# A change to a kernel

A Trainium2 kernel in Tile for eight cores. Each change is traced through the code before it is run; then its result is given, and at the end why.

## The inputs

From the reference program:

~~~python
D_MODEL = 1024
BATCH = 1
SEQ = 256
DEPTH = 2
HG_HEADS = 4
HG_DK = 64
HG_DV = 64
HG_CHUNK = 64
MLA_HEADS = 4
MLA_Q_RANK = 256
MLA_KV_RANK = 128
MLA_NOPE = 64
MLA_ROPE = 32
MLA_V = 64
MLA_QK = MLA_NOPE + MLA_ROPE
ROPE_BASE = 10000.0
CONV_CH = 256
CONV_K = 31
SB_HEADS = 4
SB_HEAD_DIM = 64
N_BRANCH = 4
BRANCH_W = 256
D_FF = 2816
FFN_CONV_K = 3
ATTN_BLOCK = 128
EPS = 1e-6
IN_COLS = (HG_HEADS * HG_DK, HG_HEADS * HG_DK, HG_HEADS * HG_DV, HG_HEADS * HG_DV,
           MLA_Q_RANK, MLA_KV_RANK, MLA_ROPE,
           2 * CONV_CH,
           SB_HEADS * SB_HEAD_DIM, SB_HEADS * SB_HEAD_DIM, SB_HEADS * SB_HEAD_DIM,
           N_BRANCH * D_MODEL)
D_IN = 4 * 256 + 256 + 128 + 32 + 512 + 3 * 256 + 4 * 1024
kernel_name = "hybrid_gated_parallel_mixer_block"
F32 = jnp.float32
_drawn_inputs = setup_float32
def setup_float32(seed: int = 0) -> dict:
    key = jax.random.key(0)
    ks = jax.random.split(key, 24)
    def nrm(k, shape, scale):
        return jax.random.normal(k, shape, F32) * scale
    def gain(k, shape):
        return 1.0 + 0.1 * jax.random.normal(k, shape, F32)
    res_scale = (2.0 * DEPTH) ** -0.5
    L = DEPTH
    return {
        "x": nrm(ks[0], (BATCH, SEQ, D_MODEL), 1.0),
        "g_mix": gain(ks[1], (L, D_MODEL)),
        "w_in": nrm(ks[2], (L, D_MODEL, D_IN), D_MODEL ** -0.5),
        "lb_logits": nrm(ks[3], (L, HG_HEADS * HG_DK), 0.5),
        "g_hg_out": gain(ks[4], (L, HG_DV)),
        "g_q_lat": gain(ks[5], (L, MLA_Q_RANK)),
        "w_uq": nrm(ks[6], (L, MLA_Q_RANK, MLA_HEADS * MLA_QK), MLA_Q_RANK ** -0.5),
        "g_kv_lat": gain(ks[7], (L, MLA_KV_RANK)),
        "w_ukv": nrm(ks[8], (L, MLA_KV_RANK, MLA_HEADS * (MLA_NOPE + MLA_V)), MLA_KV_RANK ** -0.5),
        "g_qk_q": gain(ks[9], (L, MLA_QK)),
        "g_qk_k": gain(ks[10], (L, MLA_QK)),
        "conv_w": nrm(ks[11], (L, CONV_K, CONV_CH), CONV_K ** -0.5),
        "conv_b": nrm(ks[12], (L, CONV_CH), 0.02),
        "conv_ln_g": gain(ks[13], (L, CONV_CH)),
        "conv_ln_b": nrm(ks[14], (L, CONV_CH), 0.02),
        "w_branch": nrm(ks[15], (L, N_BRANCH, BRANCH_W, D_MODEL), BRANCH_W ** -0.5),
        "w_out": nrm(ks[16], (L, D_MODEL, D_MODEL), D_MODEL ** -0.5 * res_scale),
        "g_ffn": gain(ks[17], (L, D_MODEL)),
        "w_up": nrm(ks[18], (L, D_MODEL, 2 * D_FF), D_MODEL ** -0.5),
        "ffn_conv_w": nrm(ks[19], (L, FFN_CONV_K, 2 * D_FF), FFN_CONV_K ** -0.5),
        "ffn_conv_b": nrm(ks[20], (L, 2 * D_FF), 0.02),
        "w_down": nrm(ks[21], (L, D_FF, D_MODEL), D_FF ** -0.5 * res_scale),
    }
def setup_float32(seed=0):
    import zlib
    import numpy as np
    out = dict(_drawn_inputs(seed))
    spreads = {}
    factors = {'lb_logits': 42.143,
     'g_q_lat': 7.816,
     'g_kv_lat': 4.979,
     'g_qk_q': 7.784,
     'g_qk_k': 7.972,
     'conv_b': 5.632,
     'conv_ln_b': 8.0,
     'ffn_conv_b': 5.069}
    for name, (base, spread) in spreads.items():
        noise = np.random.default_rng([zlib.crc32(name.encode()), seed]).standard_normal(out[name].shape)
        drawn = base * np.exp(spread * noise) if base else spread * noise
        out[name] = __import__('jax').numpy.asarray(drawn.astype(out[name].dtype))
    for name, factor in factors.items():
        out[name] = (out[name] * factor).astype(out[name].dtype)
    return out
def setup_inputs():
    return {k: jnp.asarray(v).astype(jnp.bfloat16) for k, v in setup_float32(0).items()}
~~~

## The kernel

This version passes the check below. Parts that the changes do not touch are left out, as marked.

~~~python
import contextlib
import ml_dtypes
import numpy as np
import concourse.bass as bass
import concourse.tile as tile
from concourse import mybir
BF = mybir.dt.bfloat16
F32 = mybir.dt.float32
F16 = mybir.dt.float16
ALU = mybir.AluOpType
ACT = mybir.ActivationFunctionType
AX = mybir.AxisListType
GROUPS = [list(range(8))]
EPS = 1e-6
S = 256
# ... lines 16 to 21 left out
def _tables():
# ... lines 23 to 34 left out
    for l in range(1, 8):
        H = 1 << (l - 1)
        low = [x for x in range(128) if (x // H) % 2 == 0]
        a = np.arange(64)
        same = (a[:, None] // H) == (a[None, :] // H)
# ... lines 40 to 46 left out
def kernel(tc, ins, outs):
# ... lines 48 to 53 left out
    V, T_, Ac, G = nc.vector, nc.tensor, nc.scalar, nc.gpsimd
    MAN = {mybir.EngineType.PE, mybir.EngineType.DVE, mybir.EngineType.Activation, mybir.EngineType.Pool}
    def bc(ap, n, axis=1):
        sh = list(ap.shape)
        return ap.unsqueeze(axis).to_broadcast(sh[:axis] + [n] + sh[axis:])
    flat = lambda ap: ap.rearrange("p a b -> p (a b)")
# ... lines 60 to 65 left out
    ):
        cur = {}
        @contextlib.contextmanager
        def psum(name, a, m, t):
            with tc.psum_pool(name=name, bufs=1) as pool:
                old = dict(cur)
                cur.update(pool=pool, a=a, m=m, t=t)
                yield
                cur.update(old)
        def ps(shape, dt=F32, tag="a"):
            return cur["pool"].tile(shape, dt, tag=tag, bufs=cur[tag], name="ps_" + tag)
# ... lines 77 to 89 left out
        xtm = wk.tile([128, 2, 1024], BF, name="xtm")
        tI = wt.tile([128, 128], F32, name="tI")
        idf = tI[:]
# ... lines 93 to 96 left out
        rowC = wt.tile([31, 2, 256], BF, name="rowC")
# ... lines 98 to 100 left out
        onesb = wt.tile([128, 256], BF, name="onesb")
# ... lines 102 to 128 left out
        def cols(l, c0, off, n, hold=None):
            d = dma(out=W[l]["wp"][:, :, c0:c0 + n], in_=win[l, :, bass.ds(off, n)].rearrange("(k p) c -> p k c", p=128))
            if hold is not None:
                dep(d, hold)
            return d
        def gate_tiles(l):
            w = W[l]
            w["gl"] = wt.tile([128, 8, 4, 128], BF, name=f"wgl{l}", tag="wgl")
            w["br"] = wt.tile([128, 8, 128], BF, name=f"wbr{l}", tag="wbr")
            w["out"] = wt.tile([128, 8, 128], BF, name=f"wout{l}", tag="wout")
        def load_gl(l, hold=None):
            for n in range(4):
                d = dma(out=W[l]["gl"][:, :, n, :], in_=win[l, :, bass.ds(pid * 128 + (C_GL + 1024 * n), 128)].rearrange("(k p) c -> p k c", p=128))
                if hold is not None:
# ... lines 143 to 147 left out
        def load_rest(l, ld):
            w = W[l]
            ld(w["br"][:], ins["w_branch"][l, :, :, bass.ds(pid * 128, 128)].rearrange("n (k p) c -> p (n k) c", p=128))
# ... lines 151 to 163 left out
        idb = wt.tile([128, 128], BF, name="idb")
        V.tensor_copy(idb[:], idf)
        onesf = wt.tile([128, 128], F32, name="onesf")
        V.memset(onesf[:], 1.0)
        idh = wt.tile([128, 128], F16, name="idh")
        G.tensor_copy(idh[:], idf)
        id2 = wt.tile([128, 128], F32, name="id2")
        G.tensor_scalar(id2[:], idf, 2.0, None, ALU.mult)
        powc = wt.tile([128, 8], F32, name="powc")
        G.memset(powc[:, 0:6], -0.5)
        G.memset(powc[:, 6:8], 0.5)
        xT = [ex.tile([128, 8, S], BF, name=f"xT{i}") for i in range(2)]
        ub = wt.tile([128, 6, 2 + S], BF, name="ub")
        G.memset(ub[:, :, 0:2], 0.0)
        rb = wt.tile([128, S], F32, name="rb")
        xown = wk.tile([128, 2, 128], BF, name="xown")
        def warm(n):
            pd = ps([128, S], F32, tag="t")
            for _ in range(n):
                T_.matmul(pd[:], onesb[:, 0:128], onesb[:], start=True, stop=True)
        colp = wt.tile([128, 8], F32, name="colp")
        ssx = wk.tile([128, 2], F32, name="ssx")
        junk = wk.tile([128, 1024], BF, name="junk")
# ... lines 187 to 214 stand in the diff
            for m in range(3):
                nc.tensor.transpose(pt[0:FT[m], m, 0:7], rowF[:, l, 128 * m:128 * m + FT[m]], idb[0:7, 0:7])
            fwf = wt.tile([128, 3, 7], F32, name=f"fwf{l}")
            nc.scalar.copy(fwf[:, 0:2, :], pt[:, 0:2, 0:7])
            nc.scalar.copy(fwf[0:96, 2, :], pt[0:96, 2, 0:7])
            w["fwf"] = fwf
        def prep_dg(l):
# ... lines 222 to 224 left out
            for m in range(3):
                n = FT[m]
                for i in range(6):
                    sc, o_ = fwf[0:n, m, i:i + 1], dg[0:n, m, i, 0:n]
                    if i in (2, 5):
                        Ac.activation(o_, idb[0:n, 0:n], ACT.Copy, scale=sc)
                    else:
                        V.tensor_scalar(o_, idb[0:n, 0:n], sc, None, ALU.mult)
            w["dg"] = dg
        def keep_warm(rhs, ident, n):
            pd = ps([128, S], F32, tag="t")
            for _ in range(n):
                nc.tensor.matmul(pd[:], ident, rhs, start=True, stop=True)
# ... lines 238 to 245 left out
        def send_x(pn, xold, g, dst, sname):
# ... lines 247 to 250 left out
            xs = ex.tile([128, S], BF, name="xs_" + sname)
            nc.vector.scalar_tensor_tensor(xs[:], pn[:], gh[:], xg[:], ALU.mult, ALU.add)
            x = wk.tile([128, S], F32, name="x_" + sname)
            nc.vector.scalar_tensor_tensor(x[:], pn[:], 0.5, xold[:], ALU.mult, ALU.add)
            sq = wk.tile([128, S], BF, name="xsq", bufs=2)
            nc.scalar.activation(sq[:], x[:], ACT.Square)
# ... lines 257 to 263 stand in the diff
            with tc.collective(replica_groups=GROUPS, shared_outs=[dst, ssa[:]], sems=2) as cc:
                r0, r1 = cc.sems
                inc0 = cc.remote_dma_broadcast_einops(dst, xs[:], remote_sem=r0, repeat="R p f -> S p R f")
                inc1 = cc.remote_dma_broadcast_einops(ssa[:], sss[:], remote_sem=r1, repeat="R p f -> S p R f")
                cc.wait_inc(r0, inc0, acquire=[dst])
                cc.wait_inc(r1, inc1, acquire=[ssa[:]])
            return x, ssa[:]
        def stats_a(sst):
            if len(sst.shape) == 3:
                ss = wk.tile([128, 2], F32, name="ss2", bufs=2)
                V.tensor_reduce(ss[:], sst.rearrange("p r f -> p f r"), AX.X, ALU.add)
                sst = ss[:]
            st = wk.tile([128, 2, 2], F32, name="stc", bufs=2)
            V.tensor_scalar(st[:, :, 1], sst, 1.0 / 1024, EPS, ALU.mult, ALU.add)
            i2 = G.tensor_tensor(st[:, :, 0], st[:, :, 1], powc[:, 0:2], ALU.pow)
            dgr = wk.tile([128, 2, 128], F32, name="dgr")
            return st, dgr, i2
        def stats_d(st, dgr):
            for j in range(2):
                V.tensor_scalar(dgr[:, j, :], idf, st[:, j, 0:1], None, ALU.mult)
        def stats_b(dgr):
# ... lines 285 to 287 left out
            Ac.copy(rb[:], prb[:])
# ... lines 289 to 292 left out
        HALF = lambda h: slice(64 * h, 64 * h + 64)
        PER = [dict() for _ in range(4)]
        def cproj(dst, w, c0, X, k_list, first, last):
            for i, k in enumerate(k_list):
                T_.matmul(dst, w[:, k % 8, c0:c0 + 128], X(k), start=(first and i == 0), stop=(last and i == len(k_list) - 1))
        def arm_mla(l, X, sst, ys, gates, hold, here):
            P_ = PER[0]
            w = W[l]["wp"]
            d = dma(out=w[:, :, 0:416], in_=win[l, :, C_CQ:C_CQ + 416].rearrange("(k p) c -> p k c", p=128))
            if hold is not None:
                dep(d, hold)
            if l == 0:
# ... lines 305 to 309 left out
                P_["msk"] = wt.tile([128, 128], BF, name="t_mla")
                tq = wt.tile([128, S], F32, name="t_rq")
                dma(out=P_["ukv"][:, 0], in_=ins["w_ukv"][0, :, bass.ds(par * 256, 256)])
                def ld_uq(ll):
                    for m in range(2):
                        dma(out=uqx[:, ll, m, :, 0:96], in_=ins["w_uq"][ll, 128 * m:128 * m + 128, bass.ds(par * 192, 192)].rearrange("p (h c) -> p h c", h=2))
                ld_uq(0)
                dma(out=flat(P_["csk"][:]), in_=tabs[2][:, :])
                dma(out=tq[:], in_=tabs[4][:, :])
                dma(out=P_["msk"][:], in_=tabs[0][:, :])
                load_gl(0)
                dma(out=P_["ukv"][:, 1], in_=ins["w_ukv"][1, :, bass.ds(par * 256, 256)])
                ld_uq(1)
            msk, csk = P_["msk"], P_["csk"][:].rearrange("p j (a f) -> p j a f", a=2)
            v2 = lambda ap: ap.rearrange("p (a b) -> p a b", a=2)
            if l == 1:
# ... lines 326 to 332 stand in the diff
                pkv = ps([128, S], F32, tag="m")
# ... lines 334 to 341 stand in the diff
                def mkr(k):
                    for j in range(2):
                        T_.matmul(pkr[:, j, :], xf_(k)[:, 128 * j:128 * j + 128], w[:, k % 8, 384:416], start=(k == 0 and j == 0), stop=(k == last and j == 1))
                def mq(m, k):
                    T_.matmul(pqs_[m][:], w[:, k % 8, 128 * m:128 * m + 128], xf_(k), start=(k == 0), stop=(k == last))
                if l == 0:
# ... lines 348 to 350 left out
                    T_.transpose(ptl[:, 0:6], rowL[:], idb[0:6, 0:6])
                    T_.transpose(ptl[:, 6:8], rowQ[:], idb[0:2, 0:2])
                    T_.transpose(ptl[:, 8:10], rowK[:], idb[0:2, 0:2])
                    V.tensor_copy(colL[:], ptl[:, 0:6])
# ... lines 355 to 373 stand in the diff
                    G.tensor_scalar(gkr[:], gkb[:], R96, None, ALU.mult)
                    xs2 = lambda ap: ap.rearrange("p (x f) -> p x f", x=2)
                    for ll in range(2):
                        G.tensor_tensor(gk[:, ll, :, 0, :], csk[:, :, 0, :], bc(gkr[:, ll, :], 2), ALU.mult)
                        for j in range(2):
                            G.tensor_tensor(xs2(gk[:, ll, j, 1, :]), xs2(csk[:, j, 1, :]), xs2(gkr[:, ll, :])[:, ::-1, :], ALU.mult)
                        if ll == 0:
                            sw = lambda l2: [G.tensor_copy(uqx[:, l2, :, :, 96 + 16 * b:112 + 16 * b].rearrange("p m h c -> p (m h) c"), uqx[:, l2, :, :, 80 - 16 * b:96 - 16 * b].rearrange("p m h c -> p (m h) c")) for b in range(2)]
                            sw(0)
                if l == 0:
                    st, dgr, _ = stats_a(sst)
# ... lines 385 to 389 left out
                lo = range(8, last + 1) if l == 0 else range(8)
                for k in lo:
                    mkv(k)
                for k in lo:
                    mkr(k)
                for k in lo:
                    mq(0, k)
# ... lines 397 to 404 left out
                V.scalar_tensor_tensor(cL[:, KV], pkv[:], gkv, cT[:, KV], ALU.mult, ALU.subtract)
                Ac.copy(kr[:], pkr[:])
                krs = wk.tile([128, 2, 32], F32, name="krs")
                for j in range(2):
                    Ac.activation(krs[:, j, :], pkr[:, j, :], ACT.Square, accum_out=sm[:, 4 + j:5 + j])
                Ac.activation(cs[:, KV], pkv[:], ACT.Square)
                rpk = wk.tile([128, 2, 2, 32], F32, name="rpk")
                krx = kr[:].rearrange("p j (x f) -> p j x f", x=2)
                G.tensor_tensor(rpk[:, 0], kr[:], gk[:, :, 0, :], ALU.mult)
                G.tensor_tensor(rpk[:, 1].rearrange("p j (x f) -> p j x f", x=2), krx[:, :, ::-1, :], gk[:, :, 1, :].rearrange("p j (x f) -> p j x f", x=2), ALU.mult)
                kre = wk.tile([128, 2, 32], F32, name="kre")
                G.tensor_tensor(kre[:], rpk[:, 0], rpk[:, 1], ALU.add)
                V.scalar_tensor_tensor(sm[:, 0:2], v_, 96 * EPS, sm[:, 4:6], ALU.mult, ALU.add)
                V.tensor_tensor(sm[:, 0:2], sm[:, 0:2], sm[:, 2:4], ALU.mult)
                pst = ps([128, 8], F32, tag="t")
                for j in range(2):
                    T_.matmul(pst[:, j:j + 1], cs[:, 512 + 128 * j:640 + 128 * j], onesb[:, 0:1], start=True, stop=True)
# ... lines 422 to 426 left out
                for k in lo:
                    mq(1, k)
                gates(0, [0])
                gql = lambda m: colL[:, 2 * l + m:2 * l + m + 1]
                M = lambda m: slice(256 * m, 256 * m + 256)
                Ac.activation(cT[:, M(0)], pqs_[0][:], ACT.Copy, scale=gql(0))
                Ac.activation(cs[:, M(0)], pqs_[0][:], ACT.Square)
                dk = wk.tile([128, 6], F32, name="dk")
                rk6 = wk.tile([128, 8], F32, name="rk6")
                V.scalar_tensor_tensor(dk[:, 4:6], pst[:, 0:2], 1.0 / 128, sm[:, 12:14], ALU.mult, ALU.add)
                V.tensor_tensor(sm[:, 6:8], sm[:, 0:2], dk[:, 4:6], ALU.mult)
                G.tensor_tensor(dk[:, 4:6], dk[:, 4:6], sm[:, 2:4], ALU.mult)
# ... lines 439 to 495 left out
                gates(0, [1])
# ... lines 497 to 500 left out
                pe = wk.tile([128, 2, 384], F16, name="pe")
                pT = wk.tile([128, 2, 384], F16, name="pT")
                pscs = []
                for h in range(2):
                    psc = ps([128, 384], F32, tag="m" if h else "a")
                    T_.matmul(psc[:, 0:128], idb[:], msk[:], start=True, stop=False)
                    T_.matmul(psc[:, 256:384], idb[:], msk[:], start=False, stop=False)
# ... lines 508 to 512 left out
                for h in range(2):
                    for j in range(2):
                        V.reduce_max(mx[:, 0, h, j:j + 1], pscs[h][:, SEG[j]], axis=AX.X)
                    V.scalar_tensor_tensor(mx[:, 1, h, :], mx[:, 0, h, :], -1.0, rq[:].rearrange("p (j h) -> p h j", h=2)[:, h, :], ALU.mult, ALU.mult)
                    for j in range(2):
                        Ac.activation(pe[:, h, SEG[j]], pscs[h][:, SEG[j]], ACT.Exp, scale=rq[:, 2 * j + h:2 * j + h + 1], bias=mx[:, 1, h, j:j + 1], accum_out=mx[:, 2, h, j:j + 1])
                ptp = [None, None]
                gates(0, [2, 3])
                gates(1, [0, 1, 2])
                for h in range(2):
# ... lines 523 to 525 left out
                    ptp[h] = ps([128, 384], F16, tag="t")
# ... lines 527 to 529 left out
                    (V.tensor_copy if h else Ac.copy)(pT[:, h, :], ptp[h][:])
                pom = ps([128, S], F32, tag="a")
                for h in range(2):
                    T_.matmul(pom[HALF(h), :], vm[:, 0, h, :], pT[:, h, 0:256], start=True, stop=False)
                    T_.matmul(pom[HALF(h), 128:256], vm[:, 1, h, :], pT[:, h, 256:384], start=False, stop=True)
                Ac.copy(ys[:], pom[:])
                gates(1, [3])
        def arm_hgrn(l, X, sst, ys, gates, hold, here):
            P_ = PER[1]
# ... lines 539 to 541 left out
            if l == 0:
                P_["tab"] = wt.tile([128, NH], BF, name="t_hg")
                dma(out=P_["tab"][:], in_=tabs[3][:, :])
                P_["gho"] = wt.tile([128, 2, 64], BF, name="gho")
                sd(out=P_["gho"][:], in_=ins["g_hg_out"][:, :].partition_broadcast(128))
# ... lines 547 to 549 left out
            msk = P_["tab"][:, 0:448].rearrange("p (a b) -> p a b", a=7)
            perm = P_["tab"][:, 448:896].rearrange("p (a b) -> p a b", a=7)
            hmask = P_["tab"][:, 896:898]
            Xf = lambda k: X[:, k, :]
            if l == 1:
                load_late(here)
            with tc.manual_schedule(engines=MAN), tc.sbuf_pool(name=f"hgrn{l}", bufs=1) as wk, psum(f"phgrn{l}", 2, 2, 2):
                if l == 0:
                    x_prep()
                st, dgr, _ = stats_a(sst)
# ... lines 560 to 566 stand in the diff
                ptv = ps([128, 2, 256], F32, tag="m")
                for j in range(2):
                    for k in range(8):
                        T_.matmul(ptv[:, j, :], X[:, k, 128 * j:128 * j + 128], w[:, k, 256:512], start=(k == 0), stop=(k == 7))
                rh = wk.tile([128, 2], F32, name="rh")
                V.tensor_scalar(rh[:], st[:, :, 0], 0.5, None, ALU.mult)
                th = wk.tile([128, S], F32, name="th")
                V.tensor_tensor(th[:], pf, rb[:], ALU.mult)
                Ac.activation(th[:], th[:], ACT.Tanh, scale=0.5)
                hh = wk.tile([128, S], F32, name="hh")
                V.scalar_tensor_tensor(hh[:], pqh, 0.5, rb[:], ALU.mult, ALU.mult)
# ... lines 578 to 585 stand in the diff
                    V.tensor_scalar(f, th[:], 0.5, 0.5, ALU.mult, ALU.add)
                else:
                    V.tensor_scalar(f, th[:], lb[:, 5:6], lb[:, 4:5], ALU.mult, ALU.add)
                Ac.activation(QK[:, 0, :], f, ACT.Copy, scale=-1.0, bias=1.0)
                V.scalar_tensor_tensor(QK[:, 1, :], tq[:], 1.0, hh[:], ALU.add, ALU.mult)
                vv = wk.tile([128, 2, 128], BF, name="h_vv")
                tg = wk.tile([128, 2, 128], F32, name="tg")
# ... lines 593 to 606 stand in the diff
                    tp = (tots[-1] if tots else f).rearrange("p (b t) -> p b t", t=2)
                    tots.append(tot[:, lv - 1, 0:128 >> (lv - 1)])
                    G.tensor_tensor(tots[-1], tp[:, :, 0], tp[:, :, 1], ALU.mult)
                for lv in range(1, 9):
                    H = 1 << (lv - 1)
                    nb = 128 // H
                    halves = [[S + H, 2], [2 * H, nb], [1, H]]
                    V.tensor_tensor(KQ[:, lv - 1].rearrange("p c (b h) -> p c b h", h=H), at(QK[:], 0, halves), at(PB[:], 0, halves), ALU.mult)
                    if lv < 8:
                        V.tensor_tensor(at(PB[:], 0, halves), at(PB[:], 0, halves), at(tv, 1, [[-1, 2], [2, nb], [0, H]]), ALU.mult)
                        tv = tots[lv - 1]
                    if lv == 1:
                        vp = wk.tile([128, 2, 7, 64], BF, name="vp")
                        for j in range(2):
                            pvp = ps([128, 7, 64], F32, tag="t")
                            for i in range(7):
# ... lines 623 to 643 stand in the diff
                            T_.matmul(pdg[:, j, :], qk[:, 128 * j:128 * j + 128], hmask, start=True, stop=True)
                        dg4 = wk.tile([128, 2, 2], F32, name="dg4")
                        Ac.copy(dg4[:], pdg[:])
                        dgA = wk.tile([128, 2, 2, 128], BF, name="dgA")
# ... lines 648 to 661 stand in the diff
                    G.tensor_scalar(rgho[:, j, :], P_["gho"][:, l, :], rh[:, j:j + 1], None, ALU.mult)
                G.tensor_tensor(sg2[:].rearrange("p (j h) v -> p j h v", j=2), sg[:].rearrange("p j (h v) -> p j h v", h=2), bc(rgho[:], 2, 2), ALU.mult)
                if l == 0:
                    ptl = ps([128, 2], BF, tag="t")
                    T_.transpose(ptl[:], P_["lbr"][:], idb[0:2, 0:2])
                    lb = wt.tile([128, 6], F32, name="lb")
                    V.tensor_copy(lb[:, 0:2], ptl[:])
                    V.tensor_tensor(lb[:, 2:3], lb[:, 1:2], lb[:, 0:1], ALU.subtract)
                    Ac.activation(lb[:, 3:4], lb[:, 2:3], ACT.Tanh, scale=0.5)
# ... lines 671 to 683 stand in the diff
                for h in range(2):
                    T_.matmul(oT[HALF(h), 128:256], vv[:, 0, HALF(h)], a8[:, h, :], start=False, stop=True)
# ... lines 686 to 692 stand in the diff
                ot = wk.tile([128, 2, 4], F32, name="ot")
                V.tensor_scalar(ot[:, 0, :], flat(poss[:]), 1.0 / 64, EPS, ALU.mult, ALU.add)
                G.tensor_tensor(ot[:, 1, :], ot[:, 0, :], powc[:, 0:4], ALU.pow)
                gs = wk.tile([128, 4, 64], BF, name="gs")
                V.tensor_tensor(gs[:], sg2[:], bc(ot[:, 1, :], 64, 2), ALU.mult)
                pgT = ps([128, S], BF, tag="t")
                for j in range(2):
                    T_.transpose(pgT[:, 128 * j:128 * j + 128], gs[:, 2 * j:2 * j + 2, :].rearrange("p h v -> p (h v)"), idb[:])
                V.tensor_tensor(ys[:], oS[:], pgT[:], ALU.mult)
                if l == 0:
                    gates(1, [1, 2, 3])
        def arm_sb(l, X, sst, ys, gates, hold, here):
            P_ = PER[2]
# ... lines 706 to 708 left out
            if l == 0:
# ... lines 710 to 713 left out
                G.memset(P_["zer"][:], 0.0)
# ... lines 715 to 718 left out
            with tc.manual_schedule(engines=MAN), tc.sbuf_pool(name=f"sb{l}", bufs=1) as wk, psum(f"psb{l}", 2, 2, 2):
                if l == 0:
                    x_prep()
                st, dgr, _ = stats_a(sst)
                stats_d(st, dgr)
                pkq = [ps([128, S], F32, tag="a") for _ in range(2)]
                cproj(pkq[0][:], w, 0, lambda k: X[:, k, :], range(8), True, True)
                stats_b(dgr)
                cproj(pkq[1][:], w, 128, lambda k: X[:, k, :], range(8), True, True)
# ... lines 728 to 730 left out
                Ac.copy(sqT[:], pkq[1][:])
# ... lines 732 to 740 left out
                G.memset(Pw[:, :, 128:129], 1.0)
                G.memset(Pw[:, :, 385:386], 1.0)
                pzs = []
                for h in range(2):
                    pz = ps([128, 384], F32, tag="m")
                    for j in range(2):
                        T_.matmul(pz[:, SEG[j]], sqT[HALF(h), 128 * j:128 * j + 128], skT[HALF(h), 0:128 * (j + 1)], start=True, stop=True)
                    for j in range(2):
                        Ac.activation(tz[:, h, SEG[j]], pz[:, SEG[j]], ACT.Tanh, scale=r16[:, j:j + 1])
                ptv = ps([128, 2, 128], F32, tag="a")
                for j in range(2):
                    for k in range(8):
                        T_.matmul(ptv[:, j, :], X[:, k, 128 * j:128 * j + 128], w[:, k, 256:384], start=(k == 0), stop=(k == 7))
                for j in range(2):
                    Ac.activation(vv[:, j, :], ptv[:, j, :], ACT.Copy, scale=st[:, j, 0:1])
                gates(0)
                gates(1, [0])
                for h in range(2):
                    V.scalar_tensor_tensor(bm[:, h, :], tz[:, h, :], 1.0, tab[:], ALU.add, ALU.mult)
                    Ac.activation(um[:, h, :], bm[:, h, :], ACT.Copy, scale=-1.0, bias=1.0)
                for h in range(2):
                    V.tensor_tensor_scan(Pw[:, h, 129:385][:, ::-1], um[:, h, 128:384][:, ::-1], zer[:, 0:256], 1.0, ALU.mult, ALU.add)
                    V.tensor_tensor_scan(Pw[:, h, 0:128][:, ::-1], um[:, h, 0:128][:, ::-1], zer[:, 0:128], 1.0, ALU.mult, ALU.add)
                    V.tensor_tensor(ww[:, h, 0:128], bm[:, h, 0:128], Pw[:, h, 1:129], ALU.mult)
                    V.tensor_tensor(ww[:, h, 128:384], bm[:, h, 128:384], Pw[:, h, 130:386], ALU.mult)
                    ptw = ps([128, 384], BF, tag="t")
                    for b in range(3):
                        T_.transpose(ptw[:, 128 * b:128 * b + 128], ww[:, h, 128 * b:128 * b + 128], idb[:])
                    Ac.copy(wT[:, h, :], ptw[:])
                pos_ = ps([128, S], F32, tag="a")
                for h in range(2):
                    T_.matmul(pos_[HALF(h), :], vv[:, 0, HALF(h)], wT[:, h, 0:256], start=True, stop=False)
                    T_.matmul(pos_[HALF(h), 128:256], vv[:, 1, HALF(h)], wT[:, h, 256:384], start=False, stop=True)
                Ac.copy(ys[:], pos_[:])
                gates(1, [1, 2, 3])
        def arm_conv(l, X, sst, ys, gates, hold, here):
            P_ = PER[3]
            w = W[l]["wp"]
            for i in range(2):
                d = dma(out=w[:, 4 * i:4 * i + 4, :], in_=win[l, 512 * i:512 * i + 512, C_CU:C_CU + 512].rearrange("(k p) c -> p k c", p=128))
                if hold is not None and i == 0:
                    dep(d, hold)
            if l == 0:
                P_["cb"] = wt.tile([1, 2, 256], BF, name="cb")
                sd(out=P_["cb"][:], in_=ins["conv_b"][:, :].unsqueeze(0))
# ... lines 786 to 790 left out
                G.memset(P_["u"][:], 0.0)
                cw0 = cw[:, 0]
            u = P_["u"]
            if l == 1:
# ... lines 795 to 803 stand in the diff
                    stats_b(dgr)
                    build_taps(0, cw0, 8, 16, G)
# ... lines 806 to 854 stand in the diff
                V.bn_aggr(mv[:, 0:2], bs[:])
                V.tensor_scalar(mv[:, 2:3], mv[:, 1:2], 1e-5, None, ALU.add)
                G.tensor_tensor(mv[:, 3:4], mv[:, 2:3], powc[:, 0:1], ALU.pow)
                xn = wk.tile([128, 256], F32, name="xn")
                V.scalar_tensor_tensor(xn[:], pcf, mv[:, 0:1], cln[:, 0, l, :], ALU.subtract, ALU.mult)
                V.scalar_tensor_tensor(xn[:], xn[:], mv[:, 3:4], cln[:, 1, l, :], ALU.mult, ALU.add)
# ... lines 861 to 863 left out
                V.scalar_tensor_tensor(yc[:], tn[:], 1.0, xn[:], ALU.add, ALU.mult)
                ptc = ps([128, 2, 128], BF, tag="t")
                for m in range(2):
                    T_.transpose(ptc[:, m, :], yc[:, 128 * m:128 * m + 128], idb[:])
                Ac.copy(ys[:], flat(ptc[:]))
        cdg = [wt.tile([128, 2, 31, 128], BF, name=f"cdg{i}") for i in range(2)]
        cw1 = cw[:, 1]
        def build_taps(ll, cw, lo, hi, eng):
            for e in range(lo, hi):
                m, tap = e // 31, e % 31
                sc, o_ = cw[:, m, tap:tap + 1], cdg[ll][:, m, tap, :]
                if eng is Ac:
                    Ac.activation(o_, idb[:], ACT.Copy, scale=sc)
                else:
                    eng.tensor_scalar(o_, idb[:], sc, None, ALU.mult)
        sst = ssx[:]
        xr = None
        hold = None
        for l in range(2):
            w = W[l]
            X = xT[0]
            ys = ex.tile([128, S], F16, name="ys", bufs=1)
            pool_g, pool_b = contextlib.ExitStack(), contextlib.ExitStack()
            pool_g.enter_context(psum(f"pg{l}", 2, 0, 0))
            pgt_ = [ps([128, 4, S], BF) for _ in range(2)]
            if l == 0:
                xps.extend(t[:] for t in pgt_)
            pgs = [flat(t[:]).bitcast(F32).rearrange("p (n t) -> p n t", n=2) for t in pgt_]
            def gate_mm(n2, parts=range(4)):
                for part in parts:
                    n = part // 2
                    for k in range(4 * (part % 2), 4 * (part % 2) + 4):
                        T_.matmul(pgs[n2][:, n, :], w["gl"][:, k, 2 * n2 + n, :], X[:, k, :], start=(k == 0), stop=(k == 7))
            gate_tiles(l)
            br_tiles(l)
            here = None
            if l == 1:
                load_gl(1, hold)
                here = Ac.copy(ssc[:], flat(sst))
# ... lines 903 to 916 stand in the diff
                load_rest(0, ld)
            pool_b.enter_context(psum(f"pb{l}", 2, 2, 2))
            man = contextlib.ExitStack()
            man.enter_context(tc.manual_schedule(engines={mybir.EngineType.PE, mybir.EngineType.DVE, mybir.EngineType.Activation}))
            ye = ex.tile([128, 8, S], F16, name="ye", bufs=1)
            allgather(ye[:], ys[:])
            tgl = wk.tile([128, 4, S], F32, name="tgl")
            def gate_out(n2):
                tg_ = tgl[:, 2 * n2:2 * n2 + 2, :]
                V.tensor_tensor(tg_, pgs[n2], bc(rb[:], 2), ALU.mult)
                Ac.activation(tg_, tg_, ACT.Tanh, scale=0.5)
            gate_out(0)
            gate_out(1)
            if l == 0:
                xr = wk.tile([128, S], F32, name="xr")
                pt = ps([128, 256], BF, tag="t")
                for j in range(2):
                    T_.transpose(pt[:, 128 * j:128 * j + 128], xown[:, j, :], idb[:])
                Ac.copy(xr[:], pt[:])
                colc = wt.tile([128, 3], F32, name="colc")
                ptc_ = ps([128, 3], BF, tag="t")
                T_.transpose(ptc_[:], rowA[:], idb[0:3, 0:3])
# ... lines 939 to 951 stand in the diff
                T_.matmul(pm_[:], idh[:], mg[:, br, :], start=(br == 0), stop=(br == 3))
            ms = ex.tile([128, S], F16, name="ms", bufs=1)
            Ac.copy(ms[:], pm_[:])
            keep_warm(ms[:], idh[:], 10)
            prep_dg(l)
            me = ex.tile([128, 8, S], F16, name="me", bufs=1)
# ... lines 958 to 961 left out
            xm, sst = send_x(px, xr, colc[:, l:l + 1], xT[1][:], f"m{l}")
# ... lines 963 to 968 left out
            X2 = xT[1]
# ... lines 970 to 972 left out
            pool_f.enter_context(psum(f"pf{l}", 4, 2, 2))
# ... lines 974 to 977 left out
            for m in range(3):
# ... lines 979 to 986 left out
                nc.vector.tensor_tensor(ub[0:n, 2 * m:2 * m + 2, 2:2 + S], pus[m][0:n], bc(rb[0:n], 2), ALU.mult)
            def conv(m):
                n = FT[m]
                pcv = ps([128, 2, S], F32, tag="m")
                for h in (1, 0):
                    for tap in range(3):
                        nc.tensor.matmul(pcv[0:n, h, :], w["dg"][0:n, m, 3 * h + tap, 0:n], ub[0:n, 2 * m + h, tap:tap + S], start=(tap == 0), stop=(tap == 2 and h == 0))
                    if h == 1:
                        nc.tensor.matmul(pcv[0:n, 1, :], fbg[:, l, 128 * m:128 * m + n], onesb[0:1, :], start=False, stop=True)
                tf = wk.tile([128, S], F32, name="tf", bufs=2)
                nc.scalar.activation(tf[0:n], pcv[0:n, 1, :], ACT.Tanh, scale=0.5)
                sf = wk.tile([128, S], F32, name="sf", bufs=2)
                nc.vector.scalar_tensor_tensor(sf[0:n], tf[0:n], 1.0, pcv[0:n, 1, :], ALU.add, ALU.mult)
                nc.vector.scalar_tensor_tensor(hid[0:n, m, :], pcv[0:n, 0, :], fwf[0:n, m, 6:7], sf[0:n], ALU.add, ALU.mult)
            conv(0)
            conv(1)
            pds = [ps([128, 2, S], F32) for _ in range(4)]
# ... lines 1004 to 1011 left out
            for d2 in range(4):
                (nc.scalar.copy if d2 % 2 else nc.vector.tensor_copy)(ai[:, 2 * d2:2 * d2 + 2, :], pds[d2][:])
            keep_warm(ai[:, 7, :], idb[:], 20)
            ao = ex.tile([128, 8, S], BF, name="ao", tag="ye", bufs=1)
# ... lines 1016 to 1037 left out
~~~

## The check

Each version is built for the chip and then run in the instruction-level simulator with its race detector on. The run must end, and the outputs must be finite and agree with the reference within bounds. A version can fail by a data race, a semaphore race, a deadlock, NaN or inf, wrong values, a read of memory that it has not written, or a refusal by the build. The simulator fills memory that was never written with NaN and refuses most reads of bytes that still belong to an earlier tile. Tile gives a tile its slot at its first write; tiles of one tag take their slots in the order in which the code first writes them, while other ready work may be reordered; a deadlock over slots is found when the kernel is built.

## Change 1, to the kernel above

~~~diff
--- before.py
+++ after.py
@@ -187,28 +187,35 @@
         tdum = wk.tile([128, 1], F32, name="tdum")
         Ac.activation(tdum[:], onesf[:, 0:1], ACT.Tanh)
         xps = []
-        def x_prep():
-            for j in range(2):
-                for k in range(8):
-                    T_.transpose(xps[k // 4][:, k % 4, 128 * j:128 * j + 128], xtm[:, j, 128 * k:128 * k + 128], idb[:])
-                Ac.activation(junk[:], xtm[:, j, :], ACT.Square, accum_out=ssx[:, j:j + 1])
-            for k in range(8):
-                pt = xps[k // 4][:, k % 4, :]
-                if k == 6:
-                    Ac.activation(xT[0][:, k, :], pt[:], ACT.Copy, scale=colp[:, k:k + 1])
-                else:
-                    V.tensor_scalar(xT[0][:, k, :], pt[:], colp[:, k:k + 1], None, ALU.mult)
-        with psum("p0", 2, 2, 2):
-            warm(3)
+        def x_prep(lo=None):
             ptc_ = ps([128, 8], BF, tag="t")
             T_.transpose(ptc_[:], rowG[:], idb[0:8, 0:8])
             V.tensor_copy(colp[:], ptc_[:])
-            ptw = ps([128, 2, 2, 32], BF, tag="m")
-            for ll in range(2):
-                for m in range(2):
-                    T_.transpose(ptw[:, ll, m, 0:31], rowC[:, ll, 128 * m:128 * m + 128], idb[0:31, 0:31])
-            cw = wt.tile([128, 2, 2, 31], F32, name="cw")
-            V.tensor_copy(cw[:], ptw[:, :, :, 0:31])
+            for j in (1, 0):
+                for k in range(8):
+                    T_.transpose(xps[k // 4][:, k % 4, 128 * j:128 * j + 128], xtm[:, j, 128 * k:128 * k + 128], idb[:])
+            sq = lambda: [Ac.activation(junk[:], xtm[:, j, :], ACT.Square, accum_out=ssx[:, j:j + 1]) for j in (1, 0)]
+            if lo is None:
+                sq()
+            X = xT[0]
+            for k in range(8):
+                pt = xps[k // 4][:, k % 4, :]
+                if k >= 4:
+                    Ac.activation(X[:, k, :], pt, ACT.Copy, scale=colp[:, k:k + 1])
+                else:
+                    V.tensor_scalar(X[:, k, :], pt, colp[:, k:k + 1], None, ALU.mult)
+            if lo is not None:
+                for k in range(8):
+                    V.scalar_tensor_tensor(lo[:, k, :], xps[k // 4][:, k % 4, :], colp[:, k:k + 1], X[:, k, :], ALU.mult, ALU.subtract)
+                sq()
+        with psum("p0", 2, 2, 2):
+            warm(3)
+        cw = wt.tile([128, 2, 2, 31], F32, name="cw")
+        def conv_cols(ll):
+            ptw = ps([128, 2, 32], BF, tag="t")
+            for m in range(2):
+                T_.transpose(ptw[:, m, 0:31], rowC[:, ll, 128 * m:128 * m + 128], idb[0:31, 0:31])
+            V.tensor_copy(cw[:, ll], ptw[:, :, 0:31])
         def prep_ffn(l):
             w = W[l]
             pt = ps([128, 3, 8], BF, tag="t")
@@ -257,7 +264,7 @@
             pss = ps([128, 2], F32, tag="t")
             for j in range(2):
                 nc.tensor.matmul(pss[:, j:j + 1], sq[:, 128 * j:128 * j + 128], onesb[:, 0:1], start=True, stop=True)
-            keep_warm(sq[:], idb[:], 8)
+            keep_warm(sq[:], idb[:], 8 if sname[0] == 'm' else 2)
             sss = ex.tile([128, 2], F32, name="sss_" + sname)
             nc.vector.tensor_copy(sss[:], pss[:])
             ssa = ex.tile([128, 8, 2], F32, name="ssa_" + sname)
@@ -326,7 +333,8 @@
                 load_late(here)
             with tc.manual_schedule(engines=MAN), tc.sbuf_pool(name=f"mla{l}", bufs=1) as wk, psum(f"pmla{l}", 2, 2, 2):
                 if l == 0:
-                    x_prep()
+                    xlo = wk.tile([128, 8, S], BF, name="xlo")
+                    x_prep(xlo)
                 if l == 1:
                     warm(6)
                     st, dgr, _ = stats_a(sst)
@@ -334,8 +342,6 @@
                 pkr = ps([128, 2, 32], F32, tag="m")
                 pqs_ = [ps([128, S], F32, tag="a") for _ in range(2)]
                 last = 15 if l == 0 else 7
-                if l == 0:
-                    xlo = wk.tile([128, 8, S], BF, name="xlo")
                 xf_ = lambda k: X[:, k, :] if k < 8 else xlo[:, k - 8, :]
                 def mkv(k):
                     T_.matmul(pkv[:], w[:, k % 8, 256:384], xf_(k), start=(k == 0), stop=(k == last))
@@ -355,19 +361,10 @@
                     V.tensor_copy(colG[:, 0:2], ptl[:, 6:8])
                     V.tensor_tensor(colG[:, 2:4], colG[:, 0:2], ptl[:, 8:10], ALU.mult)
                     for k in range(8):
-                        pt = ps([128, 256], BF, tag="t")
-                        for j in range(2):
-                            T_.transpose(pt[:, 128 * j:128 * j + 128], xtm[:, j, 128 * k:128 * k + 128], idb[:])
-                        V.scalar_tensor_tensor(xlo[:, k, :], pt[:], colp[:, k:k + 1], X[:, k, :], ALU.mult, ALU.subtract)
-                        if k >= 1:
-                            mkv(k - 1)
-                            mq(0, k - 1)
-                            mkr(k - 1)
-                            mq(1, k - 1)
-                    mkv(7)
-                    mq(0, 7)
-                    mkr(7)
-                    mq(1, 7)
+                        mkv(k)
+                        mq(0, k)
+                        mkr(k)
+                        mq(1, k)
                     QT = P_["QT"] = wt.tile([128, 2, S], F32, name="QT")
                     gk = P_["gk"] = wt.tile([128, 2, 2, 2, 32], F32, name="gk")
                     gkr = wt.tile([128, 2, 32], F32, name="gkr")
@@ -560,7 +557,7 @@
                 stats_d(st, dgr)
                 pf, pqh = [ps([128, S], F32, tag="a")[:] for _ in range(2)]
                 if l == 1:
-                    warm(4)
+                    warm(6)
                 cproj(pf, w, 0, Xf, range(8), True, True)
                 stats_b(dgr)
                 cproj(pqh, w, 128, Xf, range(8), True, True)
@@ -578,8 +575,8 @@
                 tq = wk.tile([128, S], F32, name="tq")
                 Ac.activation(tq[:], hh[:], ACT.Tanh)
                 lb = P_.get("lb")
-                PB = wk.tile([128, 2, S], F32, name="PB")
-                QK = wk.tile([128, 2, S], F32, name="QK")
+                PB = wk.tile([128, 2, S], F16, name="PB")
+                QK = wk.tile([128, 2, S], F16, name="QK")
                 G.memset(PB[:, 0, :], 1.0)
                 f = PB[:, 1, :]
                 if l == 0:
@@ -593,14 +590,13 @@
                 for j in range(2):
                     Ac.activation(vv[:, j, :], ptv[:, j, 0:128], ACT.Copy, scale=st[:, j, 0:1])
                     Ac.activation(tg[:, j, :], ptv[:, j, 128:256], ACT.Tanh, scale=rh[:, j:j + 1])
-                tot = wk.tile([128, 7, 128], F32, name="tot")
+                tot = wk.tile([128, 7, 128], F16, name="tot")
                 KQ = wk.tile([128, 8, 2, 128], BF, name="KQ")
                 def lu(ap, H):
                     v = ap.rearrange("p (b t h) -> p b t h", t=2, h=H)
                     return v[:, :, 0, :], v[:, :, 1, :]
                 def at(ap, off, dims):
                     return bass.AP(tensor=ap.tensor, offset=ap.offset + off, ap=[ap.ap[0]] + dims)
-                pAs = {}
                 tv = f
                 tots = []
                 for lv in range(1, 8):
@@ -623,21 +619,27 @@
                                 for h in range(2):
                                     T_.matmul(pvp[HALF(h), i, :], perm[:, i, :], vv[:, j, HALF(h)], start=True, stop=True)
                             Ac.copy(vp[:, j], pvp[:])
-                        pAs = [ps([128, 7, 64], F32, tag=t_) for t_ in "am"]
+                        pA4 = ps([128, 2, 4, 64], F32, tag="a")
+                        pA7 = ps([128, 2, 3, 64], F32, tag="m")
+                        am = wk.tile([128, 2, 7, 64], BF, name="am")
+                        amr = wk.tile([128, 2, 4, 64], BF, name="amr")
                     if lv < 8:
                         for j in range(2):
                             for h in range(2):
-                                T_.matmul(pAs[j][HALF(h), lv - 1, :], KQ[HALF(h), lv - 1, 0, 64 * j:64 * j + 64], KQ[HALF(h), lv - 1, 1, 64 * j:64 * j + 64], start=True, stop=True)
+                                T_.matmul(pA4[HALF(h), j, lv - 1, :] if lv < 5 else pA7[HALF(h), j, lv - 5, :], KQ[HALF(h), lv - 1, 0, 64 * j:64 * j + 64], KQ[HALF(h), lv - 1, 1, 64 * j:64 * j + 64], start=True, stop=True)
                     else:
-                        pA8 = [ps([128, 128], F32, tag=t_) for t_ in "at"]
+                        pA8 = ps([128, 2, 128], F32, tag="t")
                         for h in range(2):
-                            T_.matmul(pA8[h][:], KQ[HALF(h), 7, 0, :], KQ[HALF(h), 7, 1, :], start=True, stop=True)
+                            T_.matmul(pA8[:, h, :], KQ[HALF(h), 7, 0, :], KQ[HALF(h), 7, 1, :], start=True, stop=True)
                     if lv == 3:
                         qk = wk.tile([128, S], BF, name="qk")
                         G.tensor_tensor(qk[:], QK[:, 1, :], QK[:, 0, :], ALU.mult)
                     q_ = lv - 1 if l == 1 else lv - 4
                     if 0 <= q_ < 8:
                         gates(q_ // 4, [q_ % 4])
+                    if lv == 4:
+                        Ac.copy(amr[:], pA4[:])
+                        G.tensor_tensor(am[:, :, 0:4], amr[:], bc(msk[:, 0:4], 2), ALU.mult)
                     if lv == 5:
                         pdg = ps([128, 2, 2], F32, tag="t")
                         for j in range(2):
@@ -648,14 +650,11 @@
                         for j in range(2):
                             for h in range(2):
                                 Ac.activation(dgA[:, j, h, :], idb[:], ACT.Copy, scale=dg4[:, j, h:h + 1])
-                am = wk.tile([128, 2, 7, 64], BF, name="am")
-                for j in range(2):
-                    V.tensor_tensor(am[:, j], pAs[j][:], msk, ALU.mult)
+                V.tensor_tensor(am[:, :, 4:7], pA7[:], bc(msk[:, 4:7], 2), ALU.mult)
+                a8 = wk.tile([128, 2, 128], BF, name="a8")
+                Ac.copy(a8[:], pA8[:])
                 sg = wk.tile([128, 2, 128], F32, name="sg")
                 V.scalar_tensor_tensor(sg[:], tg[:], 1.0, ptv[:, :, 128:256], ALU.add, ALU.mult)
-                a8 = wk.tile([128, 2, 128], BF, name="a8")
-                for h in range(2):
-                    Ac.copy(a8[:, h, :], pA8[h][:])
                 sg2 = wk.tile([128, 4, 64], F32, name="sg2")
                 rgho = wk.tile([128, 2, 64], F32, name="rgho")
                 for j in range(2):
@@ -671,13 +670,13 @@
                     V.tensor_scalar(lb[:, 4:5], lb[:, 3:4], 0.25, 0.75, ALU.mult, ALU.add)
                     V.tensor_scalar(lb[:, 5:6], lb[:, 3:4], -0.25, 0.25, ALU.mult, ALU.add)
                     P_["lb"] = lb
-                oT = ps([128, S], F32, tag="m")
+                oT = ps([128, S], F32, tag="a")
                 for h in range(2):
                     for j in range(2):
                         T_.matmul(oT[HALF(h), 128 * j:128 * j + 128], vv[:, j, HALF(h)], dgA[:, j, h, :], start=(j == 0), stop=False)
-                for j in range(2):
-                    for lv in range(1, 8):
-                        H = 1 << (lv - 1)
+                for lv in range(1, 8):
+                    H = 1 << (lv - 1)
+                    for j in range(2):
                         for h in range(2):
                             o_ = lu(oT[HALF(h), 128 * j:128 * j + 128], H)[1]
                             T_.matmul(o_, vp[HALF(h), j, lv - 1, :], am[HALF(h), j, lv - 1, :], start=False, stop=False)
@@ -686,7 +685,7 @@
                 osq = wk.tile([128, S], BF, name="osq")
                 Ac.activation(osq[:], oT[:], ACT.Square)
                 oS = wk.tile([128, S], F32, name="oS")
-                V.tensor_copy(oS[:], oT[:])
+                Ac.copy(oS[:], oT[:])
                 poss = ps([128, 2, 2], F32, tag="t")
                 for j in range(2):
                     T_.matmul(poss[:, j, :], osq[:, 128 * j:128 * j + 128], hmask, start=True, stop=True)
@@ -795,9 +794,10 @@
                 load_late(here)
             with tc.manual_schedule(engines=MAN), tc.sbuf_pool(name=f"conv{l}", bufs=1) as wk, psum(f"pconv{l}", 2, 2, 2):
                 if l == 0:
+                    x_prep()
+                    conv_cols(0)
                     build_taps(0, cw0, 0, 8, V)
                     build_taps(0, cw0, 40, 44, Ac)
-                    x_prep()
                 st, dgr, _ = stats_a(sst)
                 stats_d(st, dgr)
                 if l == 0:
@@ -806,49 +806,42 @@
                     build_taps(0, cw0, 16, 30, V)
                     build_taps(0, cw0, 44, 50, Ac)
                 Xw = lambda k: X[:, k, bass.ds(par * 96, 160)]
-                pgt = ps([128, 2, 160], F32, tag="a")
-                if l == 1:
-                    warm(4)
-                for m in range(2):
-                    cproj(pgt[:, m, :], w, 256 + 128 * m, Xw, range(8), True, True)
+                pga = [ps([128, 2, 160], F32, tag="a") for _ in range(2)]
                 if l == 1:
                     stats_b(dgr)
-                pa = ps([128, 2, 160], F32, tag="a")
                 for m in range(2):
-                    cproj(pa[:, m, :], w, 128 * m, Xw, range(8), True, True)
+                    for g in (1, 0):
+                        cproj(pga[m][:, g, :], w, 256 * g + 128 * m, Xw, range(8), True, True)
                 rbw = wk.tile([128, 160], F32, name="rbw")
                 V.tensor_scalar(rbw[:], rb[:, bass.ds(par * 96, 160)], 0.5, None, ALU.mult)
                 cg = wk.tile([128, 2, 160], F32, name="cg")
                 ca = wk.tile([128, 2, 160], F32, name="ca")
                 for m in range(2):
-                    V.tensor_tensor(cg[:, m], pgt[:, m, :], rbw[:], ALU.mult)
+                    V.tensor_tensor(cg[:, m], pga[m][:, 1, :], rbw[:], ALU.mult)
                     Ac.activation(cg[:, m], cg[:, m], ACT.Tanh)
+                    V.tensor_tensor(ca[:, m], pga[m][:, 0, :], rbw[:], ALU.mult)
                 for m in range(2):
-                    V.tensor_tensor(ca[:, m], pa[:, m, :], rbw[:], ALU.mult)
                     V.scalar_tensor_tensor(u[:, m, bass.ds(par * (-32) + 32, 160)], cg[:, m], 1.0, ca[:, m], ALU.add, ALU.mult)
                 if l == 0:
                     build_taps(0, cw0, 30, 40, V)
                     build_taps(0, cw0, 50, 62, Ac)
-                gates(0)
+                if l == 0:
+                    gates(0)
                 pcc = ps([128, 2, 128], F32, tag="m")
-                for m in range(2):
-                    T_.matmul(pcc[:, m, :], P_["cb"][:, l, 128 * m:128 * m + 128], onesb[0:1, 0:128], start=(m == 0), stop=False)
+                T_.matmul(flat(pcc[:]), onesb[0:1, 0:128], P_["cb"][:, l, :], start=True, stop=False)
                 for m in range(2):
                     for tap in range(31):
-                        T_.matmul(pcc[:, m, :], cdg[l][:, m, tap, :], u[:, m, 2 + tap:130 + tap], start=False, stop=(m == 1 and tap == 30))
+                        T_.matmul(pcc[:, m, :], u[:, m, 2 + tap:130 + tap], cdg[l][:, m, tap, :], start=False, stop=(m == 1 and tap == 30))
                 if l == 0:
                     cln = wt.tile([128, 2, 2, 256], F32, name="cln")
                     G.tensor_scalar(cln[:, 0], lnb[:, 0], 0.5, None, ALU.mult)
                     G.tensor_scalar(cln[:, 1], lnb[:, 1], 0.5, None, ALU.mult)
                     P_["cln"] = cln
                 cln = P_["cln"]
-                cv = wk.tile([128, 2, 128], F32, name="cv")
-                pct = ps([128, 2, 128], F32, tag="m")
-                Ac.copy(cv[:], pcc[:])
-                for m in range(2):
-                    T_.transpose(pct[:, m, :], cv[:, m, :], idf)
+                if l == 1:
+                    gates(0)
                 gates(1)
-                pcf = flat(pct[:])
+                pcf = flat(pcc[:])
                 bs = wk.tile([128, 6], F32, name="bs")
                 V.bn_stats(bs[:], pcf)
                 mv = wk.tile([128, 4], F32, name="mv")
@@ -903,14 +896,14 @@
             args = (l, X, sst, ys, gate_mm, hold, here)
             with tc.If(kind < 2) as c0:
                 with tc.If(kind == 0) as c1:
-                    arm_conv(*args)
+                    arm_mla(*args)
                 with c1.Else():
                     arm_hgrn(*args)
             with c0.Else():
                 with tc.If(kind == 2) as c2:
                     arm_sb(*args)
                 with c2.Else():
-                    arm_mla(*args)
+                    arm_conv(*args)
             if l == 0:
                 ssc = wk.tile([128, 16], F32, name="ssc")
                 ld(xown[:], ins["x"][0, :, bass.ds(pid * 128, 128)].rearrange("(j p) d -> p j d", p=128))
@@ -939,13 +932,14 @@
                 V.tensor_copy(colc[:], ptc_[:])
                 prep_ffn(0)
                 prep_ffn(1)
+                conv_cols(1)
             warm(8)
             pm_ = ps([128, S], F32, tag="t")
             mg = wk.tile([128, 4, S], F16, name="mg")
             pbs = [ps([128, 2, S], F32, tag="m") for _ in range(2)]
             for br in range(4):
                 for kt in range(2):
-                    rhs = ye[:, 0:2, 128 * kt:128 * kt + 128] if br == 2 else ye[:, (2, 6, None, 4)[br] + kt, :]
+                    rhs = ye[:, 6:8, 128 * kt:128 * kt + 128] if br == 2 else ye[:, (2, 0, None, 4)[br] + kt, :]
                     T_.matmul(pbs[br // 2][:, br % 2, :], w["br"][:, 2 * br + kt, :], rhs, start=(kt == 0), stop=(kt == 1))
             for br in range(4):
                 V.scalar_tensor_tensor(mg[:, br, :], tgl[:, br, :], 1.0, pbs[br // 2][:, br % 2, :], ALU.add, ALU.mult)
~~~

### Trace

1. Hunks in order.
 - `x_prep(lo)`: now writes `colp` itself (tag "t"), does transposes in j order (1, 0), splits the copies k<4 on Vector and k>=4 on Scalar, and optionally forms `lo`. `p0` keeps only `warm(3)`. `cw` is filled by `conv_cols(ll)`, tag "t".
 - `send_x`: fewer warming matmuls.
 - MLA: `xlo` is allocated earlier, its fill moves into `x_prep(xlo)`, and the per-k transposes go.
 - HGRN: `warm` count; `PB`, `QK`, `tot` become F16; `pAs` becomes `pA4` (tag "a") and `pA7` (tag "m"); `pA8` becomes one tile of tag "t"; `am` is made in two parts, the first through `amr`; `a8` is one copy; `oT` moves to tag "a"; the lv/j loops swap; `oS` is copied by Scalar.
 - Conv: `x_prep` first, then `conv_cols(0)`; `pga` pair per m; operands of the tap matmuls swapped; the transpose of `cv` into `pct` removed; `gates(0)` moved for l = 1.
 - Dispatch: MLA and conv exchange kinds; the `ye` indices change; `conv_cols(1)` added.

2. `x_prep`. Is `colp` written before it is read? `V.tensor_copy(colp[:], ptc_[:])` precedes its readers, and every arm calls `x_prep` at l = 0 (the MLA, HGRN, SB and conv calls are printed). Each `xps` tile is [128,4,256] bf16 = 2048 bytes, one bank. First trip j=1, k=0 writes columns 128:256 of slice 0; last trip j=0, k=7 writes columns 0:128 of slice 3 of the second tile. These bf16 transposes do not accumulate. Scalar reads the second bank and Vector the first; the later `lo` reads of the second bank by Vector share a tile with Scalar's reads, a pair of engines that the dependency tracking covers.

3. `lo`: k=0 gives `pt*colp - X`, the same residual as the removed line. The gate matmuls overwrite these banks later, through a view of the same tiles, so the write waits for the reads. In MLA, `mkv(0..7)` uses X, then `lo = range(8, last + 1)` uses `xlo` k-8 = 0..7. `start` falls on k=0 and `stop` on k=15. The accumulation is unchanged.

4. `conv_cols`: input [31,128], identity 31x31, output [128,31] at a 64-byte pitch. The odd count zeroes slot 31 of its own row, and the copy takes 0:31. `cw[:, 0]` is written before `build_taps(0, ...)` in the conv arm. For `cw[:, 1]`, `conv_cols(1)` follows `prep_ffn(1)`; the lines that build taps for layer 1 are left out.

5. Dispatch: kind 0 is now MLA, kind 3 conv. MLA output is at `ye[:, 0 + kt]`, conv's at `ye[:, 6:8, ...]`, HGRN 2, SB 4. With two cores per kind, branch order hgrn, mla, conv, sb matches `(2, 0, None, 4)` and the special case `br == 2`.

6. Conv. Bias: lhsT [1,128], rhs [1,256], output [128 tokens, 256 channels], `start=True` over all 256 columns. Taps: lhsT `u[:, m, 2:130]` up to `u[:, m, 32:160]`, rhs a [128,128] diagonal, output tokens by channels. That equals the transpose of the former result, so `pcf = flat(pcc[:])` needs no further transpose. `pga[m]` is 2*160*4 = 1280 bytes, within a bank; the g=1 group ends before the g=0 group starts, on other columns, so cleared bits cost nothing. `bn_stats` reads one PSUM tensor, which Vector may do.

7. HGRN in F16. Could the in-place product at lv=1 break? Its first half reads f at odd positions before the second half rewrites them; the step there is 2, and in later levels `tv` has step 0, so no two-at-a-time mode arises on that product. Products of gates may underflow, where the contribution is negligible; `lb` saturated at 1 gives f = 1 and k = 0 exactly. Rounding near 5e-4 precedes bf16 `KQ`, which is coarser.

8. HGRN slots. `pA4`: 2*4*64*4 = 2048 bytes; `pA7`: 1536 bytes; `pA8`: 1024 bytes; each fits one bank. Tag "a" goes pf, pqh, `pA4`, `oT`: `oT` takes pqh's slot, read long before. Tag "t" goes the two `pvp`, `pdg`, `pA8`, each predecessor having a reader earlier in the code. `pA4` is complete at lv=4 and copied there; `pA7` has indices 0..2 for lv 5..7. Pool reads only `amr`, `msk` in SBUF. No slot cycle shows.

9. Row tiles of these matmuls. At lv<8, h=0 contracts partitions 0-63 and writes `HALF(0)`, h=1 contracts 64-127 and writes `HALF(1)`: different row tiles, but different quadrants of the bank. In the `oT` sum the half-height matmuls likewise write their own half.

10. lv=8 differs: `T_.matmul(pA8[:, h, :], KQ[HALF(h), 7, 0, :], KQ[HALF(h), 7, 1, :], start=True, stop=True)`. At h=0 the rows are 0-63, output partitions 0-127, bytes 0:512 of the bank. At h=1 the rows are 64-127, output partitions 0-127, bytes 512:1024 of the same bank. All four quadrants are common. Does anything stand between the two? The loop body holds only these matmuls, so they are adjacent in the TensorE queue, and both operands come from one `KQ` slice already waited for.

11. Does queue order suffice? The Trainium skill's TensorE page says matmuls on distinct row groups run concurrently, starting about 4 ns apart. Its PSUM page says different row tiles must not access one bank at the same time, that software has to order them, and that two such writes into one bank and quadrant raise a collision from 4 fp32 columns. Here there are 128. Dependency tracking gives two TensorE instructions queue order only. The removed form used two tiles, `for t_ in "at"`, hence two banks, as `pz` and `psc` still do per h. The merge removes that separation; disjoint columns do not restore it.

12. Remaining: the swapped loops still add to started `oT` columns; `oS` and `osq` are both Scalar reads; the fewer warm matmuls carry no data.

13. Ranking: the certain finding is the `pA8` pair, reached in layer 0 on the HGRN cores, before any output. The rest closed, save layer 1's unseen tap builder. The forecast is a PSUM bank conflict between the two row tiles, reported as a data race.

Verdict before the run: it fails with a data race (chance of passing: 15 in 100).

### Result

The version failed with a data race.

~~~text
concourse.bass_interp.WorkerRaceCondition: Worker process crashed during simulation: 3 (exit code 1), 4 (exit code 1)
Worker 3 raised bass_rust.PsumBankConflict: PSUM bank conflict (core 2): PE WRITE(ps_t_824) and the earlier PE WRITE(ps_t_824) both use PSUM bank 3, partitions 0-31, and nothing orders them: the earlier instruction is PE instruction #256 and engine PE is only synchronized with PE instructions through #162. PSUM collision: two Tensor Engine matmuls from different row tiles (stationary operands at SBUF partitions 0 and 64, tiling mode 64x128) write the same PSUM bank quadrant (partitions 0-127 and 0-127) without ordering. The PE array runs different row tiles of one tiling mode concurrently; on  [cut]
Prior Instruction I-825 :  PE Matmult wait:S[Activation_88]>=24 out=[dt.float32@ps_t_824_set:[[256, 128], [1, 128]]] in=[dt.bfloat16@KQ_706_set+1920:[[2048, 64], [1, 128]], dt.bfloat16@KQ_706_set+1792:[[2048, 64], [1, 128]]] start_tensor_calc=True stop_tensor_calc=True tile_size=(64, 128) tile_position=(0, 0) ldweights=False  layer=timed_kernel
Current Instruction I-826 :  PE Matmult out=[dt.float32@ps_t_824_set+128:[[256, 128], [1, 128]]] in=[dt.bfloat16@KQ_706_set+132992:[[2048, 64], [1, 128]], dt.bfloat16@KQ_706_set+132864:[[2048, 64], [1, 128]]] start_tensor_calc=True stop_tensor_calc=True tile_size=(64, 128) tile_position=(64, 0) ldweights=False  update:S[PE_88]+=3 layer=timed_kernel
Prior Instruction Traceback:
File "kernel.py", line 901, in kernel
arm_hgrn(*args)
File "kernel.py", line 633, in arm_hgrn
T_.matmul(pA8[:, h, :], KQ[HALF(h), 7, 0, :], KQ[HALF(h), 7, 1, :], start=True, stop=True)
~~~

## Trying a fix

Steps 10 and 11 found this fault: I-825 and I-826 are the h=0 and h=1 `pA8` matmuls, row tiles 0 and 64, both writing `ps_t_824` in bank 3. The repair must give each h its own bank; tags "a" and "t" both have room.

~~~diff
--- before.py
+++ after.py
@@ -629,7 +629,7 @@
                                 T_.matmul(pA4[HALF(h), j, lv - 1, :] if lv < 5 else pA7[HALF(h), j, lv - 5, :], KQ[HALF(h), lv - 1, 0, 64 * j:64 * j + 64], KQ[HALF(h), lv - 1, 1, 64 * j:64 * j + 64], start=True, stop=True)
                     else:
-                        pA8 = ps([128, 2, 128], F32, tag="t")
+                        pA8 = [ps([128, 128], F32, tag=t_) for t_ in "at"]
                         for h in range(2):
-                            T_.matmul(pA8[:, h, :], KQ[HALF(h), 7, 0, :], KQ[HALF(h), 7, 1, :], start=True, stop=True)
+                            T_.matmul(pA8[h][:], KQ[HALF(h), 7, 0, :], KQ[HALF(h), 7, 1, :], start=True, stop=True)
                     if lv == 3:
                         qk = wk.tile([128, S], BF, name="qk")
@@ -653,5 +653,6 @@
                 V.tensor_tensor(am[:, :, 4:7], pA7[:], bc(msk[:, 4:7], 2), ALU.mult)
                 a8 = wk.tile([128, 2, 128], BF, name="a8")
-                Ac.copy(a8[:], pA8[:])
+                for h in range(2):
+                    Ac.copy(a8[:, h, :], pA8[h][:])
                 sg = wk.tile([128, 2, 128], F32, name="sg")
                 V.scalar_tensor_tensor(sg[:], tg[:], 1.0, ptv[:, :, 128:256], ALU.add, ALU.mult)
~~~

Two live tiles never share a bank, so the row tiles no longer meet. Tag "a" now runs pf, pqh, `pA4`, `pA8[0]`, `oT`: `pA8[0]` follows the read of pqh, and `oT` follows the `amr` copy at lv 4, so no slot cycle arises, and no bank is added. The `pA4`, `pA7` and `oT` half matmuls stay in separate quadrants. What remains is a fault hidden by the first, in layer 1's tap builder or the F16 rounding. Chance of passing: 86 in 100.

The patched version passed the check.

The run confirms that the pair no longer conflicts; the patched version was not run on a chip. It cures the fault and adds no wait between the two matmuls. It gives up the single `pA8` tile and single `a8` copy. The cause's "must give each h its own bank" is too strong: a wait between the two matmuls would also do. The printed code shows no other such pair.

## Why change 1 failed

The deciding rule is on the Trainium skill's PSUM page and in the message: different row tiles of one tiling mode may not write one bank quadrant at the same time, and software must order them. Before the change the two tiles of `for t_ in "at"` kept them apart. A chip is exposed as well: the page measured error 1004 for such pairs from 4 fp32 columns per matmul. This kernel on a chip: not run.

The trace in hindsight. The forecast was right. Steps 10 and 11 decided it, with queue order correctly rejected as protection.

One incomplete statement: step 8, "Tag "t" goes the two `pvp`, `pdg`, `pA8`". The order is right, but in layer 0 `x_prep` takes a "t" tile for `ptc_` first, in layer 1 `warm(6)` takes one, `stats_b` takes one for `prb` in both layers, and `poss` and `pgT` follow `pA8`, with `ptl` before them in layer 0. The slot conclusion does not depend on it.

Step 5's "With two cores per kind" rested on left-out lines; step 4 itself marked the lines that build layer 1's taps as left out. Step 7's estimate of F16 error was a judgement. The patched version keeps the F16 tiles and the `ye` indices and passed the check.

To carry over. When a change merges per-half PSUM tiles into one, check whether the matmuls that fill it run on different row tiles (operands that start at partitions 0 and 64, for example) while writing into a common 32-partition quadrant of one bank; if so they need separate banks, separate quadrants or an explicit wait, because queue order does not separate row tiles.
